# A change to a kernel

A Trainium2 kernel in Tile. Each change is traced through the code before it is run; then its result is given, and at the end why.

## The inputs

From the reference program:

~~~python
D_MODEL = 1024
BATCH = 1
SEQ = 2048
DEPTH = 2
GRID_W = 64
CTX_LEN = 256
N_MIXERS = 4
Q_BLOCK = 128
ROPE_BASE = 10000.0
EPS = 1e-6
F32 = jnp.float32
MLA_HEADS = 16
MLA_Q_RANK = 384
MLA_KV_RANK = 256
MLA_NOPE = 64
MLA_ROPE = 32
MLA_V = 64
MLA_WIDTH = MLA_HEADS * MLA_V
GLA_HEADS = 4
GLA_DK = D_MODEL // 2
GLA_DV = D_MODEL
GLA_GATE_RANK = 16
GLA_GATE_NORM = 16.0
GLA_CHUNK = 64
GQA_HEADS = 16
GQA_KV_HEADS = 4
GQA_HEAD_DIM = 64
GQA_WIDTH = GQA_HEADS * GQA_HEAD_DIM
SSD_INNER = 2 * D_MODEL
SSD_HEAD_DIM = 64
SSD_HEADS = SSD_INNER // SSD_HEAD_DIM
SSD_GROUPS = 4
SSD_STATE = 128
SSD_CONV = 5
SSD_CHUNK = 64
SSD_XBC = SSD_INNER + 2 * SSD_GROUPS * SSD_STATE
kernel_name = "hybrid_prefix_dit_mla_gla_gqa_ssd"
~~~

The reference program's inputs, by name, type and shape:

~~~text
x: float32 [1, 2048, 1024]
c: float32 [1, 1024]
ctx: float32 [1, 256, 1024]
c_ctx: float32 [1024]
ada_w: float32 [2, 1024, 3072]
ada_b: float32 [2, 3072]
norm_g: float32 [2, 1024]
final_g: float32 [1024]
mla_w_in: float32 [1, 1024, 1696]
mla_q_norm: float32 [1, 384]
mla_w_uq: float32 [1, 384, 1536]
mla_kv_norm: float32 [1, 256]
mla_w_ukv: float32 [1, 256, 2048]
mla_w_out: float32 [1, 1024, 1024]
gla_w_in: float32 [1, 1024, 3104]
gla_w_gf: float32 [1, 16, 512]
gla_b_gf: float32 [1, 512]
gla_w_gb: float32 [1, 16, 512]
gla_b_gb: float32 [1, 512]
gla_o_norm: float32 [1, 256]
gla_w_out: float32 [1, 1024, 1024]
gqa_w_in: float32 [0, 1024, 2560]
gqa_q_norm: float32 [0, 64]
gqa_k_norm: float32 [0, 64]
gqa_w_out: float32 [0, 1024, 1024]
ssd_w_in: float32 [0, 1024, 5184]
ssd_conv_w: float32 [0, 5, 3072]
ssd_conv_b: float32 [0, 3072]
ssd_dt_bias_f: float32 [0, 32]
ssd_dt_bias_b: float32 [0, 32]
ssd_a_log_f: float32 [0, 32]
ssd_a_log_b: float32 [0, 32]
ssd_d: float32 [0, 32]
ssd_norm: float32 [0, 2048]
ssd_w_out: float32 [0, 2048, 1024]
~~~

## The kernel

This version passes the check below. Parts that the changes do not touch are left out, as marked.

~~~python
import math
from contextlib import ExitStack
import numpy as np
import concourse.bass as bass
import concourse.tile as tile
from concourse import mybir
from concourse._compat import with_exitstack
F32 = mybir.dt.float32
F32R = mybir.dt.float32r
BF16 = mybir.dt.bfloat16
AF = mybir.ActivationFunctionType
ALU = mybir.AluOpType
AX = mybir.AxisListType
PSUM = bass.MemoryType.PSUM
DRAM = bass.MemoryType.DRAM
P = 128
D = 1024
CTX = 256
SEQ = 2048
T = CTX + SEQ
KT = D // P
NT = T // P
EPS = 1e-6
QR, KVR = 384, 256
HEADS = 16
NPAIR = HEADS // 2
CHUNKS = [(0, CTX)] + [(CTX + 512 * i, 512) for i in range(SEQ // 512)]
MLA_COLS = QR + KVR + 64 + D
SCALE = 96 ** -0.5
class K:
    def __init__(self, tc):
        self.tc = tc
        self.nc = tc.nc
    def hi(self, eng, out, in_):
        nc = self.nc
        if eng == "a":
            return nc.scalar.copy(out, in_)
        if eng == "p":
            return nc.gpsimd.tensor_scalar(out, in_, 1.0, 1.0, op0=ALU.mult, op1=ALU.mult)
        return nc.vector.tensor_copy(out, in_)
    def lo(self, eng, out, in_, h):
        e = self.nc.gpsimd if eng == "p" else self.nc.vector
        return e.tensor_tensor(out, in_, h.bitcast(F32), op=ALU.subtract)
    def mm3(self, ps, terms):
        nc = self.nc
        n = len(terms)
        for i, (ah, al, bh, bl) in enumerate(terms):
            nc.tensor.matmul(ps, ah, bh, start=(i == 0), stop=False)
            nc.tensor.matmul(ps, ah, bl, start=False, stop=False)
            nc.tensor.matmul(ps, al, bh, start=False, stop=(i == n - 1))
def modulation_block(k, layer, nb, w, wp, ps, pt, gT, shT, ng, I, sel, condT, gates, gbc_d, bufs, tag="mod_s", bias=None):
# ... lines 52 to 57 left out
    if bias is None:
        bias = wp.tile([2, 512], F32, name="mod_b", tag="mod_b", bufs=bufs)
        nc.sync.dma_start(bias, I["ada_b"][layer:layer + 1, cs].to_broadcast([2, 512]))
    m = wp.tile([P, 512], F32, name="mod_s", tag=tag, bufs=bufs)
    nc.scalar.copy(m, ps[:, :512])
    nc.vector.tensor_tensor(m[0:2, :], m[0:2, :], bias, op=ALU.add)
    bank = pt if callable(pt) else lambda pt=pt: pt
# ... lines 65 to 68 left out
        for kk in range(4):
            nc.tensor.matmul(pt[:, 2 * kk:2 * kk + 2], m[:, kk * P:kk * P + P], sel[:, 0:2 * P:P], start=True, stop=True)
        k0 = (nb % 2) * 4
        dst = (shT if nb < 2 else gT)[:, k0:k0 + 4, :]
# ... lines 73 to 78 left out
    else:
        for j in range(gates):
            pt = bank()
            nc.tensor.matmul(pt, sel[:, j * P:j * P + P], m, start=True, stop=True)
            gs = wp.tile([P, 512], F32, name="mod_g", tag="mod_g", bufs=1)
            nc.scalar.copy(gs, pt)
            nc.sync.dma_start(gbc_d[j, :, (nb - 4) * 512:(nb - 4) * 512 + 512], gs)
def modulation_load(k, layer, nb, wp, dst=None):
    ws = []
    for hf in range(2):
        w = wp.tile([P, 4, 512], F32, name="mod_w", tag="mod_w") if dst is None else dst[:, 4 * hf:4 * hf + 4]
        k.nc.sync.dma_start(w, k.I["ada_w"][layer, hf * 512:hf * 512 + 512, nb * 512:nb * 512 + 512].rearrange("(k p) n -> p k n", p=P))
        ws += [w[:, kk, :] for kk in range(4)]
    return ws
def rstd_col(k, pool, ss, n, mhalf):
    nc = k.nc
    v = pool.tile([P, 1], F32, name="rs_v", tag="rs_v")
    nc.vector.tensor_scalar(v, ss, 1.0 / n, EPS, op0=ALU.mult, op1=ALU.add)
    r = pool.tile([P, 1], F32, name="rs_r", tag="rs_r")
    nc.gpsimd.tensor_tensor(r, v, mhalf, op=ALU.pow)
    return r
def body(ctx, tc, I, out, stop=99, dbg=None):
    nc = tc.nc
    k = K(tc)
    k.I = I
    def pool(name, bufs=2, side="left", space=None):
        kw = dict(name=name, bufs=bufs, side=side, reuse_waits="tile")
        if space is not None:
            kw["space"] = space
        return tc.tile_pool(**kw)
    dram = ctx.enter_context(tc.tile_pool(name="dram", bufs=1, space=DRAM))
    keep = ctx.enter_context(pool("keep", 1))
    ident = keep.tile([P, P], F32, name="ident")
    nc.sync.dma_start(ident, I["ident"])
    ones = keep.tile([P, P], F32, name="ones")
    nc.vector.memset(ones, 1.0)
    onesr = keep.tile([P, 2 * T // P], F32R, name="onesr")
    nc.vector.tensor_copy(onesr, ones[:, 0:2 * T // P])
    mhalf = keep.tile([P, 1], F32, name="mhalf")
    nc.vector.memset(mhalf, -0.5)
    epsc = keep.tile([P, 1], F32, name="epsc")
    nc.vector.memset(epsc, EPS)
    gT = [keep.tile([P, KT, 2], F32, name=f"gT{i}") for i in range(2)]
    shT = [keep.tile([P, KT, 2], F32, name=f"shT{i}") for i in range(2)]
    ng = [keep.tile([P, KT], F32, name=f"ng{i}") for i in range(2)]
    conds = ExitStack()
    cnd = conds.enter_context(pool("cond", 1))
    sel = cnd.tile([P, 2 * P], F32, name="sel")
    nc.sync.dma_start(sel, I["sel"])
    condT = cnd.tile([P, KT, 32], F32, name="condT")
    nc.vector.memset(condT, 0.0)
    gbc_d = [dram.tile([2, P, D], F32, name=f"gbc{i}_d") for i in range(2)]
    gate_d = dram.tile([KT, P, T], F32, name="gate_d")
    cqn_d = [dram.tile([P, 5, n], F32, name=f"cqn{c0}_d") for c0, n in CHUNKS]
    kr_d = [dram.tile([32, T], F32, name=f"kr{s}_d") for s in "hl"]
    k_d = [dram.tile([NPAIR, P, n], F32, name=f"k{c0}_d") for c0, n in CHUNKS]
    qn_d = [dram.tile([NPAIR, P, n], F32, name=f"qn{c0}_d") for c0, n in CHUNKS]
    qr_d = [dram.tile([NPAIR, 2, 32, n], F32, name=f"qr{c0}_d") for c0, n in CHUNKS]
    v_d = dram.tile([T, D], F32, name="v_d")
    y0_d = dram.tile([P, 2, 512], F32, name="y0_d")
    o_d = [dram.tile([NPAIR, P, n], F32, name=f"o{c0}_d") for c0, n in CHUNKS]
    xn_d = dram.tile([T, D], F32, name="xn_d")
    h_d = [[dram.tile([P, KT, 256], F32, name=f"h{s}{i}_d") for i in range(T // 256)] for s in "hl"]
    gq_d = dram.tile([4, P, SEQ], F32, name="gq_d")
    gk_d = dram.tile([4, P, T], F32, name="gk_d")
    gg_d = [dram.tile([4, P, T], F32, name=f"gg{s}_d") for s in "fb"]
    gv_d = dram.tile([T, 4, 256], F32, name="gv_d")
    gg8_d = dram.tile([SEQ, 4, 256], F32, name="gg8_d")
    on_d = dram.tile([SEQ, 4, 256], F32, name="on_d")
    pend = []
    def defer(f, n=3):
        pend.append([n, f])
    def tick(n=1):
        for p_ in pend:
            p_[0] -= n
        while pend and pend[0][0] <= 0:
            pend.pop(0)[1]()
    def store(dst, src, n=1):
        defer(lambda: nc.scalar.dma_start(dst, src), n)
    LAT = QR + KVR + 64
    w1a = ExitStack()
    wap = w1a.enter_context(pool("w1a", 1, "right"))
    wa_ = [wap.tile([P, KT, LAT], F32R, name=f"wa{s}", tag=f"wa{s}") for s in "hl"]
# ... lines 162 to 164 left out
    def w_in(dst, c0, n, ws, kt):
        nc.sync.dma_start(ws[:, :n], I["mla_w_in"][kt * P:kt * P + P, c0:c0 + n])
        def parts():
            k.hi("a" if c0 == 0 else "p", dst[0][:, kt, :], ws[:, :n])
            k.lo("p" if c0 == 0 and kt % 2 else "v", dst[1][:, kt, :], ws[:, :n], dst[0][:, kt, :])
        return parts
    with pool("p1", 2) as sp, pool("ps1", 2, space=PSUM) as psp:
        crow = sp.tile([16, P], F32, name="crow", tag="tab", bufs=1)
        nc.sync.dma_start(crow[0:8], I["c"][0].rearrange("(k p) -> k p", p=P))
        nc.sync.dma_start(crow[8:16], I["c_ctx"].rearrange("(k p) -> k p", p=P))
        nrow = sp.tile([16, P], F32, name="nrow", tag="rb", bufs=1)
        nc.sync.dma_start(nrow, I["norm_g"].rearrange("l (k p) -> (l k) p", p=P))
        pt = psp.tile([P, 512], F32, name="ptr", tag="ptr")
        nc.tensor.transpose(pt[:, :16], crow, ident[:16, :16])
        nc.scalar.activation(condT[:, :, 0:2], pt[:, :16].rearrange("p (c k) -> p k c", c=2), AF.Silu)
        nc.tensor.transpose(pt[:, 16:32], nrow, ident[:16, :16])
        for i in range(2):
            nc.vector.tensor_copy(ng[i], pt[:, 16 + 8 * i:24 + 8 * i])
        order = (0, 2, 1, 3)
        mb = [sp.tile([2, D], F32, name="mb", tag="xt", bufs=4) for _ in range(2)]
        for i in range(2):
            nc.sync.dma_start(mb[i], I["ada_b"][0:1, i * D:i * D + D].to_broadcast([2, D]))
        mw = {}
        for i, s in enumerate("hl"):
            t = wpool.tile([P, 2, KT, 512], F32, name=f"mw{i}", tag=f"wb{s}")
            for u in range(2):
                mw[order[2 * i + u]] = modulation_load(k, 0, order[2 * i + u], None, t[:, u])
            if i == 0:
                rows0 = normed_rows(k, sp, I["ctx"], 0, CTX, mhalf)
        parts = [w_in(wa_, 0, LAT, sp.tile([P, D], F32, name="ws", tag="h2", bufs=10), kt) for kt in range(KT)]
        blocks = []
        for nb in order:
            pm = [psp.tile([P, 512], F32, name="pj", bufs=4) for _ in range(2)]
# ... lines 198 to 201 left out
        for f in parts[:2]:
            f()
        next(blocks[-1], None)
        for f in parts[2:]:
            f()
        wb_ = [wpool.tile([P, KT, D], F32R, name=f"wb{s}", tag=f"wb{s}") for s in "hl"]
        gn = wpool.tile([P, 5], F32, name="gn")
        nc.sync.dma_start(gn[:, 0:3], I["mla_q_norm"].rearrange("(k p) -> p k", p=P))
        nc.sync.dma_start(gn[:, 3:5], I["mla_kv_norm"].rearrange("(k p) -> p k", p=P))
        def kv_weights():
            wu = [wap.tile([P, 4 * D + 2 * CTX], F32R, name=f"wu{s}", tag=f"wa{s}") for s in "hl"]
            w2 = [t[:, 0:4 * D].rearrange("p (f c) -> p f c", f=2) for t in wu]
            for hf in (1, 0):
                for f in range(2):
                    ws = wst.tile([P, D], F32, name="ws", tag="ws")
                    cs = slice(hf * D, hf * D + D)
                    nc.sync.dma_start(ws, I["mla_w_ukv"][f * P:f * P + P, cs])
                    k.hi("p", w2[0][:, f, cs], ws)
                    k.lo("v", w2[1][:, f, cs], ws, w2[0][:, f, cs])
            ws = wst.tile([P, D], F32, name="ws", tag="ws")
            nc.sync.dma_start(ws[:, 0:2 * CTX].rearrange("p (f t) -> p f t", f=2), cqn_d[0][:, 3:5, :])
            c2 = [t[:, 4 * D:] for t in wu]
            k.hi("p", c2[0], ws[:, 0:2 * CTX])
            k.lo("v", c2[1], ws[:, 0:2 * CTX], c2[0])
            return w2, [c.rearrange("p (f t) -> p f t", f=2) for c in c2]
        groups = [(QR + KVR, 64, "kr")] + [(P * i, P, i) for i in range(5)] + [(QR + KVR + 64 + P * i, P, ("g", i)) for i in range(8)]
        for ci, (c0, n) in enumerate(CHUNKS):
            cond = 1 if ci == 0 else 0
            if ci == 0:
                hs = transposed(k, sp, psp, rows0, n, gT[0], shT[0], cond, ident)
                hT = []
            hT += hs
            if ci == 0:
                for kt in range(KT):
                    w_in(wb_, LAT, D, wst.tile([P, D], F32, name="ws", tag="ws"), kt)()
            tab = sp.tile([64, 512], F32, name="tab", bufs=1)
            nc.sync.dma_start(tab[:, :n], I["tabk"][:, c0:c0 + n])
            raw = sp.tile([P, 5, 512], F32, name="raw", bufs=1)
            sq = sp.tile([P, 2, 512], F32, name="sq", bufs=1)
            for (w0, m, what) in groups:
                if what == ("g", 4) and ci + 1 < len(CHUNKS):
                    rows = normed_rows(k, sp, I["x"], CHUNKS[ci + 1][0] - CTX, 512, mhalf)
                if what == ("g", 7) and ci + 1 < len(CHUNKS):
                    hs = transposed(k, sp, psp, rows, 512, gT[0], shT[0], 0, ident)
                    ahead = [next(hs) for _ in range(2)]
                ps = psp.tile([P, 512], F32, name="pj", bufs=4)
                if what == ("g", 0) and ci == len(CHUNKS) - 1:
                    (wuh, wul), c_first = kv_weights()
                wh, wl, v0 = (*wa_, w0) if w0 < LAT else (*wb_, w0 - LAT)
                k.mm3(ps[:m, :n], [(wh[:, kt, v0:v0 + m], wl[:, kt, v0:v0 + m], hT[kt][:, 0, :n], hT[kt][:, 1, :n]) for kt in range(KT)])
                if what == "kr":
                    t1 = sp.tile([32, 512], F32, name="kt1", tag="s2")
                    t2 = sp.tile([32, 512], F32, name="kt2", tag="s2")
# ... lines 255 to 257 left out
                    kh = sp.tile([32, 512], F32R, name="kh", tag="g")
                    kl = sp.tile([32, 512], F32R, name="kl", tag="g")
                    k.hi("p", kh[:, :n], t1[:, :n])
                    k.lo("v", kl[:, :n], t1[:, :n], kh[:, :n])
                    store(kr_d[0][:, c0:c0 + n], kh[:, :n].bitcast(F32), 2)
                    store(kr_d[1][:, c0:c0 + n], kl[:, :n].bitcast(F32), 2)
                elif isinstance(what, int):
# ... lines 265 to 268 left out
                    else:
                        s2 = sp.tile([P, 512], F32, name="s2", tag="s2")
                        nc.scalar.activation(s2[:, :n], ps[:, :n], AF.Square)
                        nc.gpsimd.tensor_tensor(sq[:, j, :n], sq[:, j, :n], s2[:, :n], op=ALU.add)
                    if what == 4:
                        for j, fs in ((0, range(3)), (1, range(3, 5))):
                            pss = psp.tile([P, 512], F32, name="pss", bufs=1)
                            nc.tensor.matmul(pss[:, :n], ones, sq[:, j, :n], start=True, stop=True)
                            rb = sp.tile([P, 512], F32, name="rb", tag="rb", bufs=1)
                            nc.scalar.activation(rb[:, :n], pss[:, :n], AF.Sqrt, bias=epsc, scale=1.0 / (QR if j == 0 else KVR))
# ... lines 279 to 282 left out
                else:
                    g = sp.tile([P, 512], F32, name="g", tag="g")
# ... lines 285 to 295 left out
    wqh = wqp.tile([P, 3, D + 512], F32R, name="wqh")
    wql = wqp.tile([P, 3, D + 512], F32R, name="wql")
    cq3 = {}
    def load_c3(ci):
        n = CHUNKS[ci][1]
        cq = wqp.tile([P, 3, 512], F32, name="cq3", bufs=1)
        nc.sync.dma_start(cq[:, :, :n], cqn_d[ci][:, 0:3, :])
        return cq
    def q_weights(f, sp):
        for u in range(2):
            ws = sp.tile([P, 768], F32, name="ws3")
            cs = slice(768 * u, 768 * u + 768)
            nc.sync.dma_start(ws, I["mla_w_uq"][f * P:f * P + P, cs])
            k.hi("p", wqh[:, f, cs], ws)
            k.lo("v", wql[:, f, cs], ws, wqh[:, f, cs])
    with pool("p2c", 2, "right") as cp, pool("p2", 2) as sp, pool("ps2", 6, space=PSUM) as psp:
        def load_c(ci):
            c0, n = CHUNKS[ci]
            cq = cp.tile([P, 2, 512], F32, name="cq")
            nc.sync.dma_start(cq[:, :, :n], cqn_d[ci][:, 3:5, :])
            return cq
        def latent(ci):
            n = CHUNKS[ci][1]
            cq = cqs.pop(ci)
            ch = cp.tile([P, 2, 512], F32R, name="ch")
            cl = cp.tile([P, 2, 512], F32R, name="cl")
            for f in range(2):
                k.hi("p", ch[:, f, :n], cq[:, f, :n])
                k.lo("v", cl[:, f, :n], cq[:, f, :n], ch[:, f, :n])
            if ci + 2 < len(CHUNKS):
                cqs[ci + 2] = load_c(ci + 2)
            lat[ci] = (ch, cl)
        cqs = {ci: load_c(ci) for ci in range(1, 3)}
        lat = {0: c_first}
        for ci, (c0, n) in enumerate(CHUNKS):
# ... lines 331 to 335 left out
            for t in range(n // P):
                ts = slice(t * P, t * P + P)
                vs = sp.tile([P, D], F32, name="vs", bufs=3)
                for g in range(2):
                    ps = psp.tile([P, 512], F32, name="pj")
                    gs = slice(D + g * 512, D + g * 512 + 512)
                    k.mm3(ps, [(ch[:, f, ts], cl[:, f, ts], wuh[:, f, gs], wul[:, f, gs]) for f in range(2)])
                    k.hi("a" if g else "v", vs[:, g * 512:g * 512 + 512], ps)
                tick()
                store(v_d[c0 + t * P:c0 + t * P + P, :], vs)
            for pr in range(NPAIR):
                if pr == 2 and ci + 1 < len(CHUNKS):
                    latent(ci + 1)
                ps = psp.tile([P, 512], F32, name="pj")
                ws = slice(pr * P, pr * P + P)
                k.mm3(ps[:, :n], [(wuh[:, f, ws], wul[:, f, ws], ch[:, f, :n], cl[:, f, :n]) for f in range(2)])
                kk = sp.tile([P, 512], F32, name="kk", bufs=6)
                k.hi("a" if pr % 2 else "v", kk[:, :n], ps[:, :n])
                tick()
                store(k_d[ci][pr], kk[:, :n])
        tick(9)
    w1a.close()
    att = ExitStack()
    kvp = att.enter_context(pool("kv", 1, "right"))
    att_q = ExitStack()
    qsp = att_q.enter_context(pool("qs", 4, "right"))
    pmp = att_q.enter_context(pool("pmx", 3, "right", PSUM))
    kbs = [kvp.tile([P, 8 * D], F32R, name="kbs0"), kvp.tile([P, 4 * T], F32R, name="kbs1")]
    kb = [[kbs[b][:, s * T:s * T + T] for s in range(2)] for b in range(2)]
    kr = [kbs[1][:, s * T:s * T + T] for s in (2, 3)]
    def key_rows():
        for j in range(2):
            for i, r0, s in ((0, 0, 0), (0, 32, 1), (1, 0, 0)):
                tc.keep_in_program_order(nc.sync.dma_start(kr[i][64 * j + r0:64 * j + r0 + 32, :].bitcast(F32), kr_d[s]))
            tc.keep_in_program_order(nc.sync.dma_start(kr[1][64 * j + 32:64 * j + 33, :].bitcast(F32), onesr[:, 0:T // P].bitcast(F32)))
    steps = [(pr, ci) for pr in range(NPAIR) for ci in range(len(CHUNKS))]
    vts, qss, live = {}, {}, {}
    def load_k(pr, ci):
        c0, n = CHUNKS[ci]
        kf = qsp.tile([P, 2, 512], F32, name="kf", tag="qf", bufs=2)
        nc.sync.dma_start(kf[:, 0, :n], k_d[ci][pr])
        def put():
            dst = [kb[pr % 2][s][:, c0:c0 + n] for s in range(2)]
            i_ = k.hi("p", dst[0], kf[:, 0, :n])
            if pr == 0 and ci < 2:
                tc.keep_in_program_order(i_)
            k.lo("p", dst[1], kf[:, 0, :n], dst[0])
        return put
    def load_q(si):
        pr, ci = steps[si]
        c0, n = CHUNKS[ci]
        qf = qsp.tile([P, 2, 512], F32, name="qf", tag="qf", bufs=2)
        nc.sync.dma_start(qf[:, 0, :n], qn_d[ci][pr])
        for j in range(2):
            for u in range(2):
                nc.sync.dma_start(qf[64 * j + 32 * u:64 * j + 32 * u + 32, 1, :n], qr_d[ci][pr, j])
        def put():
            qs = qsp.tile([P, 2, 2, n], F32R, name="qs", tag=f"qs{n}", bufs=3 if n == 512 else 1)
            k.hi("p", qs[:, 0, :, :n], qf[:, :, :n])
            k.lo("p", qs[:, 1, :, :n], qf[:, :, :n], qs[:, 0, :, :n])
            qss[si] = qs
        return put
    tasks, puts = [], []
    def fetch(limit=2):
        if puts and (len(puts) == limit or not tasks):
            puts.pop(0)()
        if tasks:
            f, a = tasks.pop(0)
            puts.append(f(*a))
    closes, closed = [], set()
    def maxima():
        for si, (pr, ci) in enumerate(steps):
            n = CHUNKS[ci][1]
            nq = n // P
            keys = CTX if ci == 0 else T
            qs = qss[si]
            mx = qsp.tile([P, 8, 5], F32, name="mx", bufs=4)
            kh = kb[pr % 2][0]
            npart = -(-keys // 512)
            for t in range(nq):
                for b in range(npart):
                    w = min(512, keys - b * 512)
                    bs = slice(b * 512, b * 512 + w)
                    ps = [pmp.tile([P, 512], F32, name="pmx") for _ in range(2)]
                    for i, kk in enumerate((kh, kr[0])):
                        for j in range(2):
                            js = slice(64 * j, 64 * j + 64)
                            pe_op(nc.tensor.matmul(ps[j][:, :w], qs[js, 0, i, t * P:t * P + P], kk[js, bs], start=(i == 0), stop=(i == 1)))
                    for j in range(2):
                        pe_op(nc.vector.reduce_max(mx[:, j * nq + t, b:b + 1], ps[j][:, :w], axis=AX.X))
                    if (t, b) == (nq - 1, npart - 1):
                        closes.append(close(si, qs, mx, nq, npart))
                    yield
    def close(si, qs, mx, nq, npart):
        n = nq * P
        mc = qsp.tile([P, 8], F32, name="mc", bufs=3)
        pe_op(nc.vector.reduce_max(mc[:, :2 * nq], mx[:, :2 * nq, :npart], axis=AX.X))
        yield
        pt = pmp.tile([P, 512], F32, name="pmx")
        pe_op(nc.tensor.transpose(pt[:2 * nq, :P], mc[:, :2 * nq], ident))
        yield
        closed.add(si)
        mr = qsp.tile([8, P], F32R, name="mr", bufs=3)
        pe_op(nc.vector.tensor_scalar(mr[:2 * nq, :], pt[:2 * nq, :P], -1.0, None, op0=ALU.mult))
        for j in range(2):
            (nc.scalar if pinned else nc.sync).dma_start(qs[64 * j + 32:64 * j + 33, 1, 1, :n].bitcast(F32), mr[j * nq:j * nq + nq, :].bitcast(F32))
    pinned = False
    def pe_op(i_):
        return tc.keep_in_program_order(i_) if pinned else i_
    stream = maxima()
    fed, lead, due = 0, 30, 0.0
    with pool("p2q", 2) as sp, pool("ps2q", 5, space=PSUM) as psp:
        wuh, wul = wqh, wql
        for n_, shp, dt, bufs in (("kk", [P, 512], F32, 4), ("t1", [P, 512], F32, 4), ("t2", [P, 512], F32, 2), ("tabq", [P, 2, 512], F32, 1),
                                  ("ch3", [P, 3, 512], F32R, 2), ("cl3", [P, 3, 512], F32R, 2)):
            sp.tile(shp, dt, name=n_, bufs=bufs)
        def latent(ci):
            n = CHUNKS[ci][1]
            cq = cq3.pop(ci) if ci in cq3 else load_c3(ci)
            ch = sp.tile([P, 3, 512], F32R, name="ch3")
            cl = sp.tile([P, 3, 512], F32R, name="cl3")
            for f in range(3):
                i_ = k.hi("p", ch[:, f, :n], cq[:, f, :n])
                if ci == 0:
                    tc.keep_in_program_order(i_)
                k.lo("v", cl[:, f, :n], cq[:, f, :n], ch[:, f, :n])
            lat[ci] = (ch, cl)
        lat = {}
        latent(0)
        def feed():
            nonlocal fed, due
            due += 0.96
            while fed < min(due, lead):
                fed += 1
                next(stream, None)
                while closes:
                    for _ in closes.pop():
                        pass
        for ci, (c0, n) in enumerate(CHUNKS):
# ... lines 475 to 482 left out
            for pr in range(NPAIR):
                if pr == 1 and ci + 1 < len(CHUNKS):
                    latent(ci + 1)
                if (ci == 1 and pr % 2 == 0) or (ci == 2 and pr < 5) or (ci == 3 and pr in (2, 4)):
                    fetch()
                ps = psp.tile([P, 512], F32, name="pj")
                ws = slice(pr * P, pr * P + P)
                k.mm3(ps[:, :n], [(wuh[:, f, ws], wul[:, f, ws], ch[:, f, :n], cl[:, f, :n]) for f in range(3)])
                kk = sp.tile([P, 512], F32, name="kk", bufs=4)
                k.hi("a", kk[:, :n], ps[:, :n])
                tick()
                store(qn_d[ci][pr], kk[:, :n])
                if ci >= 3:
                    feed()
            tab = sp.tile([P, 2, 512], F32, name="tabq", bufs=1)
            nc.sync.dma_start(tab[:, :, :n], I["tab"][:, :, c0:c0 + n])
            for g in range(2):
                pab = []
                for r in range(2):
                    ps = psp.tile([P, 512], F32, name="pj")
                    ws = slice(D + (2 * g + r) * P, D + (2 * g + r) * P + P)
                    k.mm3(ps[:, :n], [(wuh[:, f, ws], wul[:, f, ws], ch[:, f, :n], cl[:, f, :n]) for f in range(3)])
                    pab.append(ps)
                for r in range(2):
                    t1 = sp.tile([P, 512], F32, name="t1", bufs=4)
                    t2 = sp.tile([P, 512], F32, name="t2")
# ... lines 509 to 523 left out
    with pool("p3", 2) as sp, pool("ps3", 2, space=PSUM) as psp:
        def load_v(pr):
            vt = sp.tile([P, NT, P], F32, name="vt")
            nc.sync.dma_start(vt, v_d[:, pr * P:pr * P + P].rearrange("(t p) c -> p t c", p=P))
            vts[pr] = vt
        RING = 9
        ring = sp.tile([P, RING, 2, 512], F32, name="pe", bufs=1)
        def scores(si, kt, nk):
# ... lines 532 to 535 left out
            if kt == 0:
                assert si in closed
                gt = sp.tile([P, 512], F32, name="gt")
                nc.sync.dma_start(gt[:, :n], gate_d[pr, :, CHUNKS[ci][0]:CHUNKS[ci][0] + n])
                live[si] = dict(gt=gt, acc=sp.tile([P, 2, 512], F32, name="acc"), wait=[], open=False)
            st = psp.tile([P, 2, 512], F32, name="st", bufs=2)
# ... lines 542 to 551 left out
        def slot(si, kt):
            pr, ci = steps[si]
            return (75 * pr + (3 + 18 * (ci - 1) if ci else 0) + kt) % RING
# ... lines 555 to 567 left out
        def thirds(si, kt):
            st_ = live[si]
            part = sp.tile([P, 2, 512], F32, name="part", bufs=1) if kt else st_["acc"]
# ... lines 571 to 581 left out
        def values(si, kt, nk):
            pr, ci = steps[si]
            n = CHUNKS[ci][1]
            st_ = live[si]
            if kt == 0:
                st_["po"] = psp.tile([P, 512], F32, name="po", bufs=1)
            po, pe, vt = st_["po"], ring[:, slot(si, kt)], vts[pr]
            for j in range(2):
                pe_op(nc.tensor.matmul(po[64 * j:64 * j + 64, :n], vt[:, kt, 64 * j:64 * j + 64], pe[:, j, :n], start=(kt == 0), stop=(kt == nk - 1)))
        def gated(si):
            n = CHUNKS[steps[si][1]][1]
            st_ = live[si]
            st_["ob"] = sp.tile([P, 512], F32, name="ob")
            pe_op(nc.vector.tensor_tensor(st_["ob"][:, :n], st_["po"][:, :n], st_["gt"][:, :n], op=ALU.mult))
        def finish(si):
# ... lines 597 to 600 left out
            pss = pmp.tile([P, 512], F32, name="pmx")
            for j in range(2):
                pe_op(nc.tensor.matmul(pss[64 * j:64 * j + 64, :n], ones[:, 0:64], acc[:, j, :n], start=True, stop=True))
            rs = sp.tile([P, 512], F32, name="rs", bufs=1)
# ... lines 605 to 608 left out
        def mods():
            for layer, nb in [(0, 4), (0, 5)] + [(1, nb) for nb in range(6)]:
                w = modulation_load(k, layer, nb, sp)
                yield
                bank = lambda: pmp.tile([P, 512], F32, name="pmx")
                for i, _ in enumerate(modulation_block(k, layer, nb, w, sp, bank(), bank, gT[layer], shT[layer], ng[layer], I, sel, condT, 2 - layer, gbc_d[layer], 1)):
                    if i:
                        yield
                yield
        def first_o():
            of = sp.tile([P, KT, P], F32, name="of0", tag="vt")
            nc.sync.dma_start(of, o_d[0][:, :, 0:P].rearrange("k p t -> p k t"))
            oh, ol = [qsp.tile([P, KT, P], F32R, name=f"o0{s}", tag="qf", bufs=2) for s in "hl"]
            tc.keep_in_program_order(k.hi("a", oh, of))
            tc.keep_in_program_order(k.lo("v", ol, of, oh))
            return oh, ol
        def first_y(oh, ol):
            ps = [pmp.tile([P, 512], F32, name="pmx") for _ in range(2)]
            for kt in range(KT):
                for u in range(2):
                    us = slice(u * 512, u * 512 + 512)
                    for i, (a, b) in enumerate(((oh, 0), (oh, 1), (ol, 0))):
                        nc.tensor.matmul(ps[u], a[:, kt, :], wo[kt][b][:, us], start=(kt == i == 0), stop=(kt == KT - 1 and i == 2))
            y0 = ring[:, 0]
            for u in range(2):
                nc.scalar.copy(y0[:, u, :], ps[u])
            nc.scalar.dma_start(y0_d, y0)
        def out_load(b):
            raw = []
            for u in range(2):
                ws = sp.tile([P, 2, D], F32, name="wso", tag="mod_w")
                r0 = 512 * b + 256 * u
                nc.sync.dma_start(ws, I["mla_w_out"][r0:r0 + 256, :].rearrange("(k p) n -> p k n", p=P))
                raw += [ws[:, 0, :], ws[:, 1, :]]
            return raw
        def out_weights(b, raw):
            w = kvp.tile([P, 8 * D], F32R, name=f"wo{b}", tag=f"kbs{b}")
            w2 = [w[:, 4 * D * s:4 * D * s + 4 * D].rearrange("p (k n) -> p k n", k=4) for s in range(2)]
            for kt in range(4):
                tc.keep_in_program_order(k.hi("a", w2[0][:, kt, :], raw[kt]))
                tc.keep_in_program_order(k.lo("p", w2[1][:, kt, :], raw[kt], w2[0][:, kt, :]))
                wo[4 * b + kt] = (w2[0][:, kt, :], w2[1][:, kt, :])
# ... lines 651 to 686 left out
        for i, (si, kt, nk) in enumerate(items):
# ... lines 688 to 726 left out
    w4 = [wg.tile([P, 4096], F32R, name=f"w4{i}") for i in range(4)]
# ... lines 728 to 730 left out
    def prep(h, sp, g, wbufs=2):
        cs = slice(96 + h * 768 + 384 * g, 480 + h * 768 + 384 * g)
        for kt in range(KT):
            ws = sp.tile([P, 512], F32, name="wsg", tag="wsg", bufs=wbufs)
            wv = ws[:, 0:384]
            nc.sync.dma_start(wv, I["gla_w_in"][kt * P:kt * P + P, cs])
            i_ = k.hi("a" if h == 0 else "p", win[g][0][:, kt, :], wv)
            j_ = k.lo("v", win[g][1][:, kt, :], wv, win[g][0][:, kt, :])
            if h == 0:
                tc.keep_in_program_order(i_)
                tc.keep_in_program_order(j_)
    masks = wg.tile([P, 7, 64], mybir.dt.uint8, name="masks")
    reset = wg.tile([P, 512], BF16, name="reset")
    gbias = wg.tile([P, 2, 4], F32, name="gbias")
    def prep_all(sp):
# ... lines 746 to 748 left out
        ws = sp.tile([P, 512], F32, name="wsg", tag="wsg", bufs=4)
# ... lines 750 to 754 left out
        for q in range(2):
            ws = sp.tile([P, 512], F32, name="wsg", tag="wsg", bufs=4)
# ... lines 757 to 761 left out
        for d in range(2):
            ws = sp.tile([P, 512], F32, name="wsg", tag="wsg", bufs=4)
            wt = sp.tile([P, 512], F32R, name="wsh", tag="wsg", bufs=4)
# ... lines 765 to 769 left out
    with pool("p4", 2) as sp, pool("ps4", 2, space=PSUM) as psp:
        pre = prep_all(sp)
        hf = sp.tile([P, KT, P], F32, name="hf4", bufs=1)
        gb0 = sp.tile([P, D], F32, name="gb0", bufs=1)
        for n_ in ("ss", "rs_v", "rs_r"):
            sp.tile([P, 1], F32, name=n_, tag=n_)
        sp.tile([P, D], BF16, name="junk", tag="junk", bufs=1)
        sp.tile([P, 512], F32, name="wsg", tag="wsg", bufs=4)
        def finish_rows(t, ps, xt):
            yt = sp.tile([P, D], F32, name="yt", tag="yt")
            for u in range(2):
                us = slice(u * 512, u * 512 + 512)
                nc.vector.tensor_tensor(yt[:, us], ps[u], gb0[:, us], op=ALU.mult)
            nc.gpsimd.tensor_tensor(xt, xt, yt, op=ALU.add)
            norm_rows(k, sp, xt, mhalf, yt)
            if t >= 2 or stop == 4:
                nc.scalar.dma_start(xn_d[t * P:t * P + P, :], xt)
            return yt
        def to_hT(t, xh):
            cond = 1 if t < 2 else 0
            for u in range(2):
                pt = psp.tile([P, 512], F32, name="ptr4", tag="ptr4")
# ... lines 792 to 796 left out
            h2 = sp.tile([P, 2, KT, P], F32R, name="h24", tag="h24", bufs=1)
# ... lines 798 to 801 left out
        def load_o(t):
            of = sp.tile([P, KT, P], F32, name="of", tag="of")
            oc, ot = (0, t * P) if t < 2 else (1 + (t - 2) // 4, (t - 2) % 4 * P)
            nc.sync.dma_start(of, o_d[oc][:, :, ot:ot + P].rearrange("k p t -> p k t"))
            return of
        held = []
        ofs = {t: load_o(t) for t in range(1, 3)}
        parts = {}
        def split_o(t):
            of = ofs.pop(t)
            oh, ol = parts[t] = [sp.tile([P, KT, P], F32R, name=f"o{s}", tag=f"o{s}{t % 2}", bufs=1) for s in "hl"]
            k.hi("p" if t == 1 else "a", oh, of)
            k.lo("p" if t == 1 else "v", ol, of, oh)
            if t + 2 < NT:
                ofs[t + 2] = load_o(t + 2)
        split_o(1)
        for t in range(NT):
# ... lines 819 to 821 left out
            xt = sp.tile([P, D], F32, name="xt4", tag="xt4")
            nc.sync.dma_start(xt, I["ctx"][0, ts, :] if t < 2 else I["x"][0, t * P - CTX:t * P - CTX + P, :])
            ps = []
            if t == 0:
                y0 = sp.tile([P, 2, 512], F32, name="y0", tag="yt")
# ... lines 827 to 832 left out
            for u in range(2 if t else 0):
                us = slice(u * 512, u * 512 + 512)
                p_ = psp.tile([P, 512], F32, name="py", bufs=3)
# ... lines 836 to 851 left out
    LOG = 1.0 / 16.0
    late = ExitStack()
    ltp = late.enter_context(pool("late", 1))
    rT = ltp.tile([P, T], F32R, name="rT", tag="rT")
    gpr = ExitStack()
    gp = gpr.enter_context(pool("gp", 2))
    gp.tile([P, 512], F32, name="wsg", tag="wsg", bufs=2)
    def terms(ps, ts):
        n = len(ts)
        for i, (ah, al, bh, bl) in enumerate(ts):
            nc.tensor.matmul(ps, ah, bh, start=(i == 0), stop=False)
            nc.tensor.matmul(ps, ah, bl, start=False, stop=False)
            nc.tensor.matmul(ps, al, bh, start=False, stop=(i == n - 1))
            if i % 2 == 1:
                tick()
                yield
    loads = [0]
    def load_h(ci):
        c0 = 256 * ci
        pair = []
        for s in range(2):
            ht = gp.tile([P, KT, 256], F32R, name=f"ht{s}", tag=f"ht{s}{loads[0] % 2}", bufs=1)
            nc.sync.dma_start(ht.bitcast(F32), h_d[s][ci])
            pair.append(ht)
        loads[0] += 1
        return [(pair[0][:, kt, :], pair[1][:, kt, :]) for kt in range(KT)]
    def ranks(ci, hk):
        c0 = 256 * ci
        ps = pjp.tile([P, 512], F32, name="pp")
        yield from terms(ps[:96, :256], [(wr[0][:, kt, :], wr[1][:, kt, :], hk[kt][0], hk[kt][1]) for kt in range(KT)])
        rh = gp.tile([96, 512], F32R, name="rh", tag="e5", bufs=5)
        cs = slice(c0, c0 + 256)
        k.hi("a", rh[:, :256], ps[:96, :256])
        k.hi("v", rT[0:64, cs], rh[0:64, :256].bitcast(F32))
        k.lo("v", rT[64:96, cs], ps[64:96, :256], rh[64:96, :256])
    def keys(h, ci, hk, g):
        c0 = 256 * ci
        ps = pjp.tile([P, 512], F32, name="pp")
        yield from terms(ps[:, :256], [(win[g][0][:, kt, 0:P], win[g][1][:, kt, 0:P], hk[kt][0], hk[kt][1]) for kt in range(KT)])
        e = gp.tile([P, 512], F32, name="qke", tag="e5", bufs=5)
        if g == 0:
            nc.scalar.activation(e[:, 0:256], ps[:, 0:256], AF.Copy, scale=P ** -0.5)
            defer(lambda: nc.sync.dma_start(gq_d[h, :, c0 - CTX:c0 - CTX + 256], e[:, 0:256]))
        else:
            nc.vector.tensor_copy(e[:, 0:256], ps[:, 0:256])
            defer(lambda: nc.sync.dma_start(gk_d[h, :, c0:c0 + 256], e[:, 0:256]))
    def decays(h, c0, n):
        for d in range(2):
            ps = pjp.tile([P, 512], F32, name="pp")
            nc.tensor.matmul(ps[:, :n], gw[:, d, h * P:h * P + P], rT[0:96, c0:c0 + n], start=True, stop=True)
            e = gp.tile([P, 512], F32, name="ge", tag="e5", bufs=5)
            m = gp.tile([P, 512], F32, name="gm", tag="e5", bufs=5)
# ... lines 904 to 912 left out
    def rows(h, ci, hk, g):
        ps = pjp.tile([P, 512], F32, name="pp")
        for t in range(2):
            ts = slice(t * P, t * P + P)
            yield from terms(ps[:, 256 * t:256 * t + 256], [(hk[kt][0][:, ts], hk[kt][1][:, ts], win[g][0][:, kt, P:384], win[g][1][:, kt, P:384]) for kt in range(KT)])
        e = gp.tile([P, 512], F32, name="vge", tag="e5", bufs=5)
        nc.scalar.copy(e, ps)
        r0 = 256 * ci if g else 256 * ci - CTX
        defer(lambda: nc.sync.dma_start((gv_d if g else gg8_d)[r0:r0 + 256, h, :].rearrange("(t p) d -> p t d", p=P), e.rearrange("p (t d) -> p t d", t=2)))
    NC2 = T // 256
    ORDER = list(range(1, NC2)) + [0]
    seq = list(range(NC2)) + 3 * ORDER + ORDER[:-1]
    hks = []
    def next_h():
        while len(hks) < 2 and seq:
            hks.append(load_h(seq.pop(0)))
        return hks.pop(0)
# ... lines 930 to 959 left out
    sp = cst.enter_context(pool("co", 2, "right"))
    psp = cst.enter_context(pool("psc", 2, space=PSUM))
    def view(t, off, dims):
        a = t[:, 0, 0:1]
        return bass.AP(tensor=a.tensor, offset=a.offset + off, ap=[list(a.ap[0])] + [list(d) for d in dims])
    def block(h, blk, dirs, need_q):
        c0 = 0 if blk < 0 else CTX + blk * 512
        w = CTX if blk < 0 else 512
        qk = sp.tile([P, 2, 512], F32, name="qk", tag="qk")
        b = sp.tile([P, 2, 512], F32, name="b", tag="b")
        v = sp.tile([P, 4, 256], F32, name="v", tag="v")
        tot = sp.tile([P, 2, 4], F32, name="tot", tag="tot")
# ... lines 972 to 982 left out
    def khat(d, qk, b, nch):
        w = nch * P
        e = sp.tile([P, 512], F32, name="ke", tag="ke", bufs=1)
        bc = b[:, d, :w].rearrange("p (c t) -> p c t", t=P)
        last = bc[:, :, (P - 1) if d == 0 else 0]
        nc.vector.tensor_tensor(e[:, :w].rearrange("p (c t) -> p c t", t=P), last.unsqueeze(2).to_broadcast([P, nch, P]), bc, op=ALU.subtract)
        nc.scalar.activation(e[:, :w], e[:, :w], AF.Exp, scale=LOG)
        nc.vector.tensor_tensor(e[:, :w], e[:, :w], qk[:, 1, :w], op=ALU.mult)
        return e
    def khat_rows(e, nch):
        w = nch * P
        pt = psp.tile([P, 512], F32, name="pk", tag="pk")
        for i in range(nch):
            nc.tensor.transpose(pt[:, i * P:i * P + P], e[:, i * P:i * P + P], ident)
        kt_ = sp.tile([P, 512], F32, name="kt_", tag="kt_", bufs=1)
        nc.scalar.copy(kt_[:, :w], pt[:, :w])
        return kt_
    def updates(kh, v, chunks):
        out_ = {}
        for i, c in enumerate(chunks):
            if i % 2 == 0:
                ps = psp.tile([P, 2, 256], F32, name="pk", tag="pk")
            nc.tensor.matmul(ps[:, i % 2, :], kh[:, c * P:c * P + P], v[:, c, :], start=True, stop=True)
            out_[c] = ps[:, i % 2, :]
        return out_
    def advance(add, tot_c, s_in, s_out):
        if s_in is None:
            nc.vector.tensor_copy(s_out, add)
        else:
            nc.vector.scalar_tensor_tensor(s_out, s_in, tot_c, add, op0=ALU.mult, op1=ALU.add)
    def core(h, after=None):
        s_b = sp.tile([P, 16, 256], F32, name="s_b", tag="s_b", bufs=1)
        sc = sp.tile([P, 256], F32, name="sc", tag="sc", bufs=1)
        order = (-1, 3, 2, 1, 0)
        def stage1(blk):
            qk, b, v, tot, nch = block(h, blk, (1,), False)
            return khat(1, qk, b, nch), v, tot, nch
# ... lines 1020 to 1036 left out
        def factors(c, li):
            hl = 64 >> li
            nn = 512 // (2 * hl)
            ex = sp.tile([P, 2, 512], F32, name="ex", tag="ex", bufs=3)
# ... lines 1041 to 1046 left out
            df = sp.tile([P, 2, 512], F32, name="df", tag="df", bufs=1)
# ... lines 1048 to 1053 left out
        def half(t, u, cross):
            b = 64 * (1 - u if cross else u)
            return t.rearrange("p (c t) -> p c t", t=P)[64 * u:64 * u + 64, :, b:b + 64]
        def quarters(qq, kk, cross):
            pg = psp.tile([P, 512], F32, name="pg", tag="pg")
            for i in range(4):
                for u in range(2):
                    a, b = i * P + 64 * u, i * P + 64 * (1 - u if cross else u)
                    nc.tensor.matmul(pg[64 * u:64 * u + 64, 64 * i:64 * i + 64], kk[:, a:a + 64], qq[:, b:b + 64], start=True, stop=True)
            return pg
        def four(t, ps=slice(None)):
            return t[ps, 0:256].rearrange("p (c t) -> p c t", t=64)
        def pairs(c, li, ex):
            pg = quarters(*ex, li == 0)
            if li == 0:
                nc.scalar.copy(half(c["at"], 0, True), four(pg, slice(0, 64)))
                nc.vector.tensor_copy(half(c["at"], 1, True), four(pg, slice(64, 128)))
            else:
                nc.vector.copy_predicated(four(c["ad"]), masks[:, li, :].unsqueeze(1).to_broadcast([P, 4, 64]), four(pg))
        def placed(c):
            for u in range(2):
                nc.scalar.copy(half(c["at"], u, False), four(c["ad"], slice(64 * u, 64 * u + 64)))
        def begin(blk):
            while q_at[0] < 16 * h + 2 * blk + 2 + (h == 3):
                next(proj, None)
            qk, b, v, tot, _ = block(h, blk, (0, 1), True)
            return dict(qk=qk, b=b, v=v, tot=tot, blk=blk)
        def middle(c):
            qe = sp.tile([P, 2, 512], F32, name="qe", tag="qe")
            nc.scalar.activation(qe, c["b"], AF.Exp, scale=LOG)
            nc.vector.tensor_tensor(qe, qe, c["qk"][:, 0, :].unsqueeze(1).to_broadcast([P, 2, 512]), op=ALU.mult)
            c["qe"] = qe
            c["ke"] = khat(0, c["qk"], c["b"], 4)
            c["at"] = sp.tile([P, 512], F32, name="at", tag="at", bufs=1)
            c["ad"] = sp.tile([P, 256], F32, name="ad", tag="ad", bufs=1)
            pg = quarters(c["qk"][:, 0, :], c["qk"][:, 1, :], False)
            nc.scalar.activation(c["ad"], pg[:, 0:256], AF.Copy, scale=2.0)
        def gate(c):
            gt = sp.tile([P, 4, 256], F32, name="gt8", tag="gt8", bufs=1)
            nc.sync.dma_start(gt, gg8_d[c["blk"] * 512:c["blk"] * 512 + 512, h, :].rearrange("(c p) d -> p c d", p=P))
            c["gt"] = gt
        def gate2(c):
            sg = sp.tile([P, 4, 256], F32, name="sg", tag="df", bufs=1)
            nc.scalar.activation(sg, c["gt"], AF.Exp, scale=-1.0)
            nc.scalar.activation(sg, sg, AF.Ln, bias=1.0)
            nc.scalar.activation(sg, sg, AF.Exp, scale=-1.0)
            nc.vector.tensor_tensor(c["gt"], c["gt"], sg, op=ALU.mult)
        qk, b, v, tot, nch = block(h, -1, (0,), False)
        kh = khat_rows(khat(0, qk, b, nch), nch)
# ... lines 1103 to 1107 left out
        for i in range(2):
            s2 = sp.tile([P, 256], F32, name="sf", tag="sf", bufs=5)
# ... lines 1110 to 1115 left out
        for blk in range(4):
# ... lines 1117 to 1136 left out
            for i in range(4):
                if i in add:
                    s2 = sp.tile([P, 256], F32, name="sf", tag="sf", bufs=5)
# ... lines 1140 to 1143 left out
            sq = sp.tile([P, 4], F32, name="oss", tag="oss", bufs=1)
            osb = sp.tile([P, 4, 256], F32, name="osb", tag="osb", bufs=1)
            for i2 in range(2):
                po = psp.tile([P, 2, 256], F32, name="po", tag="po", bufs=1)
# ... lines 1148 to 1151 left out
                    nc.tensor.matmul(po[:, i1, :], c["at"][:, cs], c["v"][:, i, :], start=True, stop=False)
# ... lines 1153 to 1155 left out
                for i1 in range(2):
                    i = 2 * i2 + i1
                    junk = sp.tile([P, 256], BF16, name="ojunk", tag="ojunk", bufs=1)
                    nc.scalar.activation(junk, osb[:, i, :], AF.Square, accum_out=sq[:, i:i + 1])
                yield 1.5
            rr = sp.tile([P, 4], F32, name="orr", tag="orr", bufs=1)
# ... lines 1162 to 1174 left out
    NCORE, NFILL, LEAD = 148, 215, 20
# ... lines 1176 to 1187 left out
    def out_rows(t):
        rs_ = slice(t * P, t * P + P)
        on = fp.tile([P, D], F32, name="on")
        nc.sync.dma_start(on, on_d[rs_].rearrange("p h d -> p (h d)"))
        xt = fp.tile([P, D], F32, name="xt6", bufs=3)
        nc.sync.dma_start(xt, xn_d[CTX + t * P:CTX + t * P + P, :])
        oh = fp.tile([P, KT, P], F32R, name="oh6")
        ol = fp.tile([P, KT, P], F32R, name="ol6")
        for u in range(2):
            pt = fps.tile([P, 512], F32, name="ptr6", bufs=1)
# ... lines 1198 to 1205 left out
        for u in range(2):
            us = slice(u * 512, u * 512 + 512)
            ps = fps.tile([P, 512], F32, name="py6")
            yield from terms(ps, [(oh[:, kt, :], ol[:, kt, :], w2[kt][0][:, us], w2[kt][1][:, us]) for kt in range(KT)])
            nc.vector.tensor_tensor(xt[:, us], ps, xt[:, us], op=ALU.add)
        ss = fp.tile([P, 1], F32, name="ss", tag="ss")
        junk = fp.tile([P, D], BF16, name="junk", tag="junk", bufs=1)
# ... lines 1213 to 1233 left out
    def after(blk):
        ready[0] = blk + 1
    fin = ltp.tile([P, 2 * D + 2], F32, name="fin", tag="rT")
# ... lines 1237 to 1240 left out
    def out_w(b, wp, tag, w):
        t2 = [w4[2 * (1 - b) + s].rearrange("p (k n) -> p k n", k=4) for s in range(2)]
        for kt in range(4):
            for c0 in range(0, D, w):
                ws = wp.tile([P, w], F32, name="ws6", tag=tag)
                cs = slice(c0, c0 + w)
                nc.sync.dma_start(ws, I["gla_w_out"][(4 * b + kt) * P:(4 * b + kt) * P + P, cs])
                nc.vector.scalar_tensor_tensor(ws, ws, on_g[:, kt % 2:kt % 2 + 1], gb[:, cs], op0=ALU.mult, op1=ALU.mult)
                k.hi("a", t2[0][:, kt, cs], ws)
                k.lo("v", t2[1][:, kt, cs], ws, t2[0][:, kt, cs])
                yield
            w2[4 * b + kt] = (t2[0][:, kt, :], t2[1][:, kt, :])
# ... lines 1253 to 1287 left out
def normed_rows(k, sp, src, r0, n, mhalf):
    nc = k.nc
    xs = []
    for t in range(n // P):
        xt = sp.tile([P, D], F32, name="xt", tag="xt", bufs=4)
        nc.sync.dma_start(xt, src[0, r0 + t * P:r0 + t * P + P, :])
        norm_rows(k, sp, xt, mhalf)
        xs.append(xt)
    return xs
def norm_rows(k, sp, xt, mhalf, dst=None):
    nc = k.nc
    ss = sp.tile([P, 1], F32, name="ss", tag="ss")
    junk = sp.tile([P, D], BF16, name="junk", tag="junk", bufs=1)
    nc.scalar.activation(junk, xt, AF.Square, accum_out=ss)
    r = rstd_col(k, sp, ss, D, mhalf)
    nc.gpsimd.tensor_scalar(xt if dst is None else dst, xt, r, 1.0, op0=ALU.mult, op1=ALU.mult)
def transposed(k, sp, psp, xs, n, gT, shT, cond, ident):
    nc = k.nc
    for kt in range(KT):
        pt = psp.tile([P, 512], F32, name="ptr", tag="ptr")
        for t in range(n // P):
            nc.tensor.transpose(pt[:, t * P:t * P + P], xs[t][:, kt * P:kt * P + P], ident)
        hf = sp.tile([P, 512], F32, name="hf", tag="hf")
        nc.vector.tensor_scalar(hf[:, :n], pt[:, :n], gT[:, kt, cond:cond + 1], shT[:, kt, cond:cond + 1], op0=ALU.mult, op1=ALU.add)
        h2 = sp.tile([P, 2, 512], F32R, name="h2", tag="h2", bufs=10)
        k.hi("a", h2[:, 0, :n], hf[:, :n])
        k.lo("v", h2[:, 1, :n], hf[:, :n], h2[:, 0, :n])
        yield h2
def kernel(**inputs):
    import concourse.bacc as bacc
    from concourse.bass_utils import run_bass_kernel_spmd
    nc = bacc.Bacc("TRN2", target_bir_lowering=False, num_devices=1)
    arrays = layout({n: np.asarray(v) for n, v in inputs.items()})
    aps = {n: nc.dram_tensor(f"in_{n}", v.shape, mybir.dt.from_np(v.dtype), kind="ExternalInput").ap() for n, v in arrays.items()}
    out = nc.dram_tensor("out", (1, SEQ, D), F32, kind="ExternalOutput").ap()
    with tile.TileContext(nc) as tc:
        with ExitStack() as ctx:
            body(ctx, tc, aps, out)
    r = run_bass_kernel_spmd(nc, [{f"in_{n}": v for n, v in arrays.items()}], core_ids=[0])
    return r.results[0]["out"]
def layout(inputs):
# ... lines 1329 to 1332 left out
    kr = w[:, 640:672][:, halves]
# ... lines 1334 to 1350 left out
    a["tab"] = np.stack([np.tile(cos, (8, 1)), np.tile(sin, (8, 1))], axis=1).astype(f)
# ... lines 1352 to 1370 left out
~~~

## The check

Each version is built for the chip and then run in the instruction-level simulator with its race detector on. The run must end, and the outputs must be finite and agree with the reference within bounds. A version can fail by a data race, a semaphore race, a deadlock, NaN or inf, wrong values, a read of memory that it has not written, or a refusal by the build. The simulator fills memory that was never written with NaN and refuses most reads of bytes that still belong to an earlier tile. Tile gives a tile its slot at its first write; tiles of one tag take their slots in the order in which the code first writes them, while other ready work may be reordered; a deadlock over slots is found when the kernel is built.

## Change 1, to the kernel above

~~~diff
--- before.py
+++ after.py
@@ -365,7 +365,7 @@
     kr = [kbs[1][:, s * T:s * T + T] for s in (2, 3)]
     def key_rows():
         for j in range(2):
-            for i, r0, s in ((0, 0, 0), (0, 32, 1), (1, 0, 0)):
+            for i, r0, s in ((0, 0, 0), (0, 32, 0), (1, 0, 1)):
                 tc.keep_in_program_order(nc.sync.dma_start(kr[i][64 * j + r0:64 * j + r0 + 32, :].bitcast(F32), kr_d[s]))
             tc.keep_in_program_order(nc.sync.dma_start(kr[1][64 * j + 32:64 * j + 33, :].bitcast(F32), onesr[:, 0:T // P].bitcast(F32)))
     steps = [(pr, ci) for pr in range(NPAIR) for ci in range(len(CHUNKS))]
@@ -392,7 +392,11 @@
         def put():
             qs = qsp.tile([P, 2, 2, n], F32R, name="qs", tag=f"qs{n}", bufs=3 if n == 512 else 1)
             k.hi("p", qs[:, 0, :, :n], qf[:, :, :n])
-            k.lo("p", qs[:, 1, :, :n], qf[:, :, :n], qs[:, 0, :, :n])
+            k.lo("p", qs[:, 1, 0, :n], qf[:, 0, :n], qs[:, 0, 0, :n])
+            k.hi("p", qs[:, 1, 1, :n], qs[:, 0, 1, :n].bitcast(F32))
+            for j in range(2):
+                rs_ = slice(64 * j + 32, 64 * j + 64)
+                k.lo("p", qs[rs_, 0, 1, :n], qf[rs_, 1, :n], qs[rs_, 1, 1, :n])
             qss[si] = qs
         return put
     tasks, puts = [], []
@@ -417,10 +421,15 @@
                     w = min(512, keys - b * 512)
                     bs = slice(b * 512, b * 512 + w)
                     ps = [pmp.tile([P, 512], F32, name="pmx") for _ in range(2)]
-                    for i, kk in enumerate((kh, kr[0])):
+                    for j in range(2):
+                        js = slice(64 * j, 64 * j + 64)
+                        pe_op(nc.tensor.matmul(ps[j][:, :w], qs[js, 0, 0, t * P:t * P + P], kh[js, bs], start=True, stop=False))
+                    for u in range(2):
                         for j in range(2):
-                            js = slice(64 * j, 64 * j + 64)
-                            pe_op(nc.tensor.matmul(ps[j][:, :w], qs[js, 0, i, t * P:t * P + P], kk[js, bs], start=(i == 0), stop=(i == 1)))
+                            js = slice(64 * j + 32 * u, 64 * j + 32 * u + 32)
+                            us = slice(u * w // 2, (u + 1) * w // 2)
+                            ks = slice(b * 512 + us.start, b * 512 + us.stop)
+                            pe_op(nc.tensor.matmul(ps[j][:, us], qs[js, 1, 1, t * P:t * P + P], kr[0][js, ks], start=False, stop=True))
                     for j in range(2):
                         pe_op(nc.vector.reduce_max(mx[:, j * nq + t, b:b + 1], ps[j][:, :w], axis=AX.X))
                     if (t, b) == (nq - 1, npart - 1):
~~~

### Trace

1. The hunks.
 - `key_rows`: the source index `s` changes for two of the three loads. `kr[0]` rows 64j+32.. now take `kr_d[0]`, and `kr[1]` rows 64j.. take `kr_d[1]`. Destinations are unchanged.
 - `put` in `load_q`: the single `k.lo` becomes a `lo` on the nope part, a `hi` copy into `qs[:, 1, 1]`, and two 32-partition `lo` writes into `qs[rs_, 0, 1]`. Tag `qs{n}` and its buffers are unchanged.
 - `maxima`: the rope matmul over 64 rows becomes two matmuls over 32 rows, each on half the columns of `ps[j]` (tag `pmx`, one bank each), reading `qs[js, 1, 1]` and `kr[0]`.

2. Key rows. For j=0, `kr[0]` rows 0..31 hold the high part Kh and rows 32..63 hold Kh again. `kr[1]` rows 0..31 hold Kl, and row 32 holds ones from `kr[1][64 * j + 32:64 * j + 33, :]`. For j=1 the same holds at 64, 96 and 96 for the ones. Does any row lose its writer? The three destinations per j are the old ones, so the written rows are exactly the old ones. `kr_d[0]` and `kr_d[1]` are both filled by the two `store(kr_d[...` lines.

3. Query rows. `qf[64 * j + 32 * u:..., 1, :n]` is loaded from `qr_d[ci][pr, j]` for u=0 and u=1, so both 32-row halves hold the same rope query q.
 - After `k.hi("p", qs[:, 0, :, :n], ...)`, `qs[:, 0, 1]` is Qh in both halves.
 - `k.hi("p", qs[:, 1, 1, :n], qs[:, 0, 1, :n].bitcast(F32))` puts Qh in both halves of `[1, 1]`.
 - The loop then overwrites `qs[32:64, 0, 1]` and `qs[96:128, 0, 1]` with `qf - Qh` = Ql, taking Qh from `qs[rs_, 1, 1]`.

 Could the overwrite pass the copy that reads the same bytes? Tile tracks the tile's read-then-write and write-then-read, and both operations sit on GpSimd, each on its own partitions. No order is missing.

4. Does the three-term sum survive? Before, `[0,1]·kr[0]` was Qh·Kh + Qh·Kl, and `[1,1]·kr[1]` was Ql·Kh plus the maximum row. Now `[0,1]·kr[0]` is Qh·Kh + Ql·Kh, and `[1,1]·kr[1]` over 33 rows is Qh·Kl plus `mr`·1. The terms are the same, grouped otherwise. The lines of `scores` that use them are left out, so which rows it takes is not visible. `kr[1]` is written only in 33 rows per half, as before.

5. Legality on GpSimd: the operands start at partitions 32 and 96, both inputs and the output share the range, and all are in SBUF. The bitcast input is F32 with an F32R output, as in the other `hi` calls. GpSimd touches no PSUM here. These operands are sound.

6. The row overwritten by `close`. The DMA writes `qs[64 * j + 32:64 * j + 33, 1, 1, :n]`, a row the new u=1 matmul reads as Qh. Can the negated maximum enter the product? `closes.append(close(...))` comes only at `(t, b) == (nq - 1, npart - 1)`, after every matmul of that step has been issued, and the DMA depends on `mr`, which depends on all of `mx`. Tile also records the write after those reads. The row still holds Qh in every matmul.

7. `maxima` values. For ci=0, `w` = 256: u=0 takes columns 0..127, u=1 takes 128..255. For ci=1, b=0: 0..255 and 256..511. For b=4, `w` = 2304-2048 = 256: `ks` = 2048..2175 and 2176..2303, inside T. Each column gets nope Qh·Kh over 64 rows plus rope Qh·Kh over one 32-row half. The maximum misses only the small Qh·Kl, and it is used as the shift of a softmax, so finite results stay close. The flags: `start=True` covers `ps[j][:, :w]`, setting bits on every column for all 128 output partitions. The two `start=False` halves therefore accumulate on set bits. `stop` has no observable effect in hardware according to the Trainium skill's PSUM page. The arithmetic is right.

8. Row tiles and banks. Trace t=0, b=0, ci=1, with `ps[0]` in bank A and `ps[1]` in bank B:
 - nope j=0: rows 0..63 to A, columns 0..511; nope j=1: rows 64..127 to B.
 - u=0, j=0: rows 0..31 to A, columns 0..255; u=0, j=1: rows 64..95 to B, columns 0..255.
 - u=1, j=0: rows 32..63 to A, columns 256..511; u=1, j=1: rows 96..127 to B, columns 256..511.

 Previously every write to A came from row tile 0..63 and every write to B from row tile 64..127, so one bank belonged to one row tile. Now A receives writes from row tile 0..31 and then from row tile 32..63, which share no row group.

 Is anything between them an order? The matmul between, u=0 j=1, runs on rows 64..95 and occupies neither group. The TensorE page of the Trainium skill has matmuls on distinct row groups running concurrently, starting about 4 ns apart, while 256 columns take over 100 ns. So the two streams overlap in time.

9. Do disjoint columns save it? The PSUM page of the Trainium skill says different row tiles cannot access the same bank at the same time, that software must synchronise them, and that two TensorE writes from different row tiles of one tiling mode into one bank × quadrant raise `PSUM_COLLISION`; the bank and quadrant count, not the address. Each output has M=128, so both matmuls write all four quadrants of bank A. Disjoint columns are no protection.

10. Does Tile or `pe_op` order them? `pe_op` returns the instruction unpinned or keeps it in program order; that is queue order on TensorE. Tile gives two TensorE instructions queue order only, which is not enough across row tiles that write one bank; a PSUM tile of its own for each row tile would keep them apart. Here both halves use the one tile `ps[j]`. Matmuls starting and completing in program order does not keep the two streams apart in the bank. No semaphore wait lies between u=0 and u=1. The suspicion stands.

11. Does it repeat? The same pair occurs for bank B (rows 64..95 and 96..127), at every `(t, b)` and every step, the first already in `feed()`, in the phase of the query projections.

12. Remaining places. The PSUM tile count and the SBUF tags are unchanged, so neither space nor slot order moves. `reduce_max` reads `ps[j]` after all three writers, by tracked dependencies. The matmul operands share their start rows (0, 32, 64, 96), which are legal tile positions.

13. Weighing. The algebra holds, the bytes are written, and the closing DMA is ordered. The fault found is two row tiles writing one PSUM bank with only queue order between them, met at the first trip of `maxima`, before any score is used. The forecast is an unordered PSUM access, a bank conflict reported as a race. A checker that did not model row-tile collisions would not report this conflict.

Verdict before the run: it fails with a data race (chance of passing: 14 in 100).

### Result

The version failed with a data race.

~~~text
PsumBankConflict: PSUM bank conflict (core 0): PE WRITE(pmx_4457) and the earlier PE WRITE(pmx_4457) both use PSUM bank 5, partitions 0-31, and nothing orders them: the earlier instruction is PE instruction #2676 and engine PE is only synchronized with PE instructions through #2628. PSUM collision: two Tensor Engine matmuls from different row tiles (stationary operands at SBUF partitions 0 and 32, tiling mode 32x128) write the same PSUM bank quadrant (partitions 0-127 and 0-127) without ordering. The PE array runs different row tiles of one tiling mode concurrently; on trn2 this is NRT error 1004 (PSUM_COLLISION) at 4 or more fp32 columns per matmul and silently wrong sums at 1-2 columns.
Prior Instruction I-4461 :  PE Matmult wait:S[Pool_49]>=125 out=[dt.float32@pmx_4457_set:[[512, 128], [1, 128]]] in=[dt.float32r@kbs1_3831_set+4608:[[9216, 32], [1, 128]], dt.float32r@qs_4300_set+768:[[1024, 32], [1, 128]]] start_tensor_calc=False stop_tensor_calc=True tile_size=(32, 128) tile_position=(0, 0)  update:S[PE_49]++1
Current Instruction I-4463 :  PE Matmult wait:S[DMAHW2_49]>=400 out=[dt.float32@pmx_4457_set+128:[[512, 128], [1, 128]]] in=[dt.float32r@kbs1_3831_set+299648:[[9216, 32], [1, 128]], dt.float32r@qs_4300_set+33536:[[1024, 32], [1, 128]]] start_tensor_calc=False stop_tensor_calc=True tile_size=(32, 128) tile_position=(32, 0)  update:S[PE_49]++1
~~~

## Trying a fix

Steps 8 to 10 found this: `pmx_4457` is `ps[0]`, I-4461 is u=0 at row 0, I-4463 is u=1 at row 32, and bank 5 is shared. A repair must give each bank one 32-row tile; four separate banks exceed `pmx`'s three buffers.

~~~diff
--- before.py
+++ after.py
@@ -425,10 +425,7 @@
                         js = slice(64 * j, 64 * j + 64)
                         pe_op(nc.tensor.matmul(ps[j][:, :w], qs[js, 0, 0, t * P:t * P + P], kh[js, bs], start=True, stop=False))
-                    for u in range(2):
-                        for j in range(2):
-                            js = slice(64 * j + 32 * u, 64 * j + 32 * u + 32)
-                            us = slice(u * w // 2, (u + 1) * w // 2)
-                            ks = slice(b * 512 + us.start, b * 512 + us.stop)
-                            pe_op(nc.tensor.matmul(ps[j][:, us], qs[js, 1, 1, t * P:t * P + P], kr[0][js, ks], start=False, stop=True))
+                    for j in range(2):
+                        js = slice(64 * j, 64 * j + 32)
+                        pe_op(nc.tensor.matmul(ps[j][:, :w], qs[js, 1, 1, t * P:t * P + P], kr[0][js, bs], start=False, stop=True))
                     for j in range(2):
                         pe_op(nc.vector.reduce_max(mx[:, j * nq + t, b:b + 1], ps[j][:, :w], axis=AX.X))
~~~

Each head now adds its 32-row rope product over all `w` columns from one row tile, 0 for `ps[0]` and 64 for `ps[1]`, so the reported pair is gone. Tile counts and the regrouped factors stay. The rows read exclude the one that `close` overwrites. The remaining risks are the left-out lines of `scores`, which must fit the new grouping, and a later fault that the early stop hid. Passing is the likelier outcome. Chance of passing: 84 in 100.

The patched version passed the check.

The run confirms that with one 32-row tile per bank the conflict is gone, and that the regrouped factors give accepted values; nothing was run on a chip. The patch cures the fault and gives up the column halves and their overlap. "A repair must give each bank one 32-row tile" is too strong: a wait on the first matmul's completion before the second would also order them. The Pool `lo` calls at partitions 32 and 96 remain.

## Why change 1 failed

The deciding rule stands in the message and on the page that step 9 names: different row tiles may not access one bank at the same time, and software must order them. Disjoint columns do not help. Before the change every matmul into one `ps[j]` used the same 64-row tile, so queue order was enough. A chip would be harmed: 128 columns is well above 4, the case that the message ties to error 1004.

The trace in hindsight. Steps 8 and 9, with step 10's point that queue order is not enough, decided it.

Step 3 is false: "each on its own partitions". The `lo` calls touch partitions 32 to 63 and 96 to 127, which the `hi` copy also writes or reads. Counted from the start partition, cores 0 and 1 serve both `lo` calls, against cores 2, 3 and 6, 7 in the copy, so it takes a wait or an explicit drain to order them. Whether one is emitted is not shown, and the patched version keeps these lines.

Step 7 is false where it says that the maximum "misses only the small Qh·Kl". That holds against the old maximum, but the score that it shifts also contains Ql·Kh, by step 4's own sum.

Step 10 is false: "No semaphore wait lies between u=0 and u=1". The second matmul, I-4463, waits on a DMA semaphore, but by the message nothing orders it after I-4461.

The first result settles step 13's doubt: the checker models row tiles. Step 4's use in `scores` rests on left-out lines; the patched version passed with the new grouping.

To carry over. When a matmul is split into narrower row groups, check that matmuls from different row tiles of one tiling mode do not write the same 32-partition quadrant of one PSUM bank with only TensorE queue order between them, even at disjoint columns.
